# A change to a kernel

A Trainium2 kernel in raw Bass. Each change is traced through the code before it is run; then its result is given, and at the end why.

## The inputs

From the reference program:

~~~python
D_MODEL = 1024
BATCH = 1
SEQ = 512
DEPTH = 2
N_MIXERS = 2
RMS_EPS = 1e-6
L2_EPS = 1e-6
GDN_HEADS = 8
GDN_DK = 128
GDN_DV = 128
GDN_CONV = 4
GDN_CHUNK = 64
GDN_QK_WIDTH = GDN_HEADS * GDN_DK
GDN_V_WIDTH = GDN_HEADS * GDN_DV
GDN_IN_WIDTH = 2 * GDN_QK_WIDTH + 2 * GDN_V_WIDTH + 2 * GDN_HEADS
DIL_GROUPS = ((128, 1), (512, 4), (2048, 16))
N_DIL_GROUPS = 3
DIL_HEADS_PER_GROUP = 8
DIL_HEAD_DIM = 64
DIL_TOTAL_HEADS = N_DIL_GROUPS * DIL_HEADS_PER_GROUP
DIL_IN_WIDTH = 3 * DIL_TOTAL_HEADS * DIL_HEAD_DIM
DIL_OUT_WIDTH = DIL_HEADS_PER_GROUP * DIL_HEAD_DIM
ALIBI_MAX_BIAS = 8.0
FFN_HIDDEN = -(-8 * D_MODEL // (3 * 256)) * 256
GRID_W = 64
CTX_LEN = 256
HEAD_DIM = 64
NA_HEADS = 6
NA_WIN_R = 8
NA_WIN_C = 16
SG_GROUPS = 4
SG_CHUNK = 128
GQA_Q_HEADS = 6
GQA_KV_HEADS = 2
Q_BLOCK = 128
ROPE_THETA = 10000.0
D_A = NA_HEADS * HEAD_DIM
D_B = SG_GROUPS * HEAD_DIM
D_C = GQA_Q_HEADS * HEAD_DIM
D_MIX = D_A + D_B + D_C
D_KV_C = GQA_KV_HEADS * HEAD_DIM
N_MOD = 6
def setup_inputs(seed=0):
    out = dict(first_inputs(seed))
    for name, value in second_inputs(seed + 1).items():
        if name != "x":
            out[name + "_2"] = value
    return out
def setup_inputs(seed=0):
    import zlib
    import numpy as np
    out = dict(_drawn_inputs(seed))
    spreads = {}
    factors = {'norm_mix': 4.924,
     'norm_ffn': 4.906,
     'gdn_norm_w': 8.0,
     'dil_q_norm': 8.0,
     'dil_k_norm': 8.0,
     'b_mod_2': 3.411,
     'rpb_2': 40.598,
     'b_s_2': 31.312,
     'g_sgu_2': 31.084,
     'g_q_2': 8.0,
     'g_k_2': 8.0,
     'g_out_2': 8.0}
    for name, (base, spread) in spreads.items():
        noise = np.random.default_rng([zlib.crc32(name.encode()), seed]).standard_normal(out[name].shape)
        drawn = base * np.exp(spread * noise) if base else spread * noise
        out[name] = jnp.asarray(drawn.astype(out[name].dtype))
    for name, factor in factors.items():
        out[name] = (out[name] * factor).astype(out[name].dtype)
    return out
~~~

## The kernel

This version passes the check below. Parts that the changes do not touch are left out, as marked.

~~~python
from contextlib import ExitStack
from functools import partial
import numpy as np
import concourse.bass as bass
from concourse import mybir
F32 = mybir.dt.float32
F32R = mybir.dt.float32r
ALU = mybir.AluOpType
ACT = mybir.ActivationFunctionType
AX = mybir.AxisListType.X
M, A_, SUB = ALU.mult, ALU.add, ALU.subtract
S, LC, D = 512, 256, 1024
# ... lines 13 to 20 left out
C_C, C_BMOD, C_GQ, C_GK, C_GOUT, C_LN, C_BS = 133, 149, 245, 247, 249, 265, 329
# ... lines 22 to 79 left out
class Book:
    def __init__(self):
        self.begin(True)
        self.stands = {}
# ... lines 84 to 89 left out
    def at(self, *name):
        if self.counting and name not in self.stands:
            return None, 0
        return self.stands[name]
class Lane:
    def __init__(self, book, sem):
        self.book, self.sem, self.n = book, sem, 0
    def done(self, *name):
        self.n += 16
        self.book.stands[name] = (self.sem, self.n)
        return self.sem, 16
    def also(self, *name):
        self.book.stands[name] = (self.sem, self.n)
class Eng:
    def __init__(self, book, sem):
        self.book, self.sem = book, sem
    def begin(self, e):
        self.e, self.n, self.seen, self.table = e, 0, {}, None
    def done(self, *name):
        self.n += 1
        self.book.note(name, self.sem, self.n)
        return self.sem, 1
    def mark(self, *name):
        self.book.note(name, self.sem, self.n)
    def wait_ge(self, sem, n):
        if n and self.seen.get(id(sem), 0) < n:
            self.seen[id(sem)] = n
            self.e.wait_ge(sem, n)
class Ring:
    def __init__(self, tiles):
        self.tiles = tiles
        self.slot = {}
        self.begin()
# ... lines 123 to 133 left out
        before, self.held[s] = self.held[s], name
        self.slot[name] = s
        return self.tiles[s], before
    def of(self, *name):
        return self.tiles[self.slot.get(name, 0)]
class Piece:
    def __init__(self, tag, n, load, col, kt, width, streams, final, evac, tok=False, fourth=False):
        self.tag, self.n, self.load, self.col, self.kt, self.width = tag, n, load, col, kt, width
        self.streams, self.final, self.evac, self.tok, self.fourth = streams, final, evac, tok, fourth
# ... lines 143 to 153 left out
        return (2, self.width) if self.tok else (self.kt, 128)
class Stream:
# ... lines 156 to 166 stand in the diff
        order = [s for s, x in enumerate(head[0].streams) if x][::-1]
# ... lines 168 to 180 stand in the diff
            continue
        if i + 2 < len(pieces):
            yield "split", pieces[i + 2], 0, 0
        if p.tok:
# ... lines 185 to 192 stand in the diff
                for s, x in enumerate(p.streams):
                    for q in range(x.n // 128):
                        yield "evac", p, q, s
            continue
        for s, x in enumerate(p.streams):
# ... lines 198 to 206 stand in the diff
        self.gain, self.key, self.h, self.hi, self.lo = gain, key, h, hi, lo
        self.J = 4 if gain is not None else 2
class Place:
    def __init__(self, wz, g5, g5s, cb, cbr, cbf, ct, rt):
        self.wz, self.g5, self.g5s, self.cb, self.cbr, self.cbf, self.ct, self.rt = wz, g5, g5s, cb, cbr, cbf, ct, rt
def build(nc, a, out):
    ctx = ExitStack()
    with ctx:
# ... lines 215 to 218 left out
        def view(v, shape):
            if len(shape) == 2:
                v = v.rearrange("p (a b) -> p a b", a=shape[0])
            elif len(shape) == 3:
# ... lines 223 to 229 left out
        SQ_ = [sb(f"SQ{i}", [128, 512]) for i in range(2)]
        RR_ = [sb(f"RR{i}", [128, 512]) for i in range(2)]
# ... lines 232 to 255 left out
        at = book.at
# ... lines 257 to 264 left out
        PS = Ring(banks)
        SQ, RR = Ring(SQ_), Ring(RR_)
# ... lines 267 to 299 left out
        def activate(o, i, fn, **kw):
            if fn in (ACT.Exp, ACT.Ln) and act.table != "log":
                act.e.preload_act_table_set("natural_log_exp_and_others")
                act.table = "log"
            elif fn in (ACT.Silu, ACT.Gelu_apprx_tanh, ACT.Sigmoid):
                act.table = "other"
            return act.e.activation(o, i, fn, **kw)
        def act_square(src, n, *name):
            q, before = SQ.take(*name)
            if before:
                act.wait_ge(*at("sq read", *before))
            activate(q[:, 0:n], src, ACT.Square).then_inc(*act.done("square", *name))
        def pe_square(k, count, n, mat, *name):
            ps = PS.of(*name) if k else bank(*name)
            pe.wait_ge(*at("square", *name, k))
            pe.e.matmul(ps[:, 0:n], mat, SQ.of(*name, k)[:, 0:n], start=(k == 0),
                        stop=(k == count - 1)).then_inc(*pe.done("sq read", *name, k))
# ... lines 317 to 356 left out
        def columns(tag, c0, c1, kt, streams, evac):
            out_ = []
            for c in range(c0, c1, 512):
                w = min(512, c1 - c)
                out_ += [Piece(tag, (c - c0) // 128 + j, (tag, (c - c0) // 512), j, kt, 128, streams,
                               j == w // 128 - 1, evac) for j in range(w // 128)]
            return out_
        def by_tokens(tag, width, streams, evac, fourth=False):
# ... lines 365 to 372 left out
        def product_name(p, n, s):
            return "product", p.tag, n, s
# ... lines 375 to 384 left out
        def pe_products(pieces, wh, lead=1, between={}, idle={}):
# ... lines 386 to 389 left out
            for what, p, n, s in steps(pieces, lead):
# ... lines 391 to 414 left out
                for k in range(p.kt):
                    for g in group:
                        t = pe_tile(g, s, PS.of(*product_name(g, g.n, s)), k)
                        if k == p.kt - 1:
                            t.then_inc(*pe.done(*product_name(g, g.n, s)))
# ... lines 420 to 432 left out
        def pe_token_products(p, hi, lo):
            c, before = p.n, {}
            tiles = [(s, q, x) for s, x in enumerate(p.streams) for q in range(x.n // 128)]
            if c == 0:
                for s, q, x in tiles:
                    before[q, s] = PS.take(*product_name(p, q, s))[1]
                    PS.keep(*product_name(p, q, s))
            for m, (s, q, x) in enumerate(tiles):
                name = product_name(p, q, s)
# ... lines 442 to 454 left out
                elif m == len(tiles) - 1:
                    t.then_inc(*pe.done("tokens", p.tag, c))
        def act_split(p, wh):
# ... lines 458 to 462 left out
            activate(hi, p.pick(ring[WSLOT.of(p.load)]), ACT.Copy).then_inc(*act.done("w hi", p.tag, p.n))
# ... lines 464 to 468 left out
        def act_products(pieces, wh, ahead=0, lead=1, taken=(), behind={}):
            for what, p, n, s in steps(pieces, lead):
                if what == "split" and p not in pieces[:ahead]:
                    act_split(p, wh)
                    if pieces.index(p) in behind:
# ... lines 474 to 485 stand in the diff
                    p.evac.pool(n, s, PS.of(*product_name(p, n, s)), product_name(p, n, s))
        def rows_of(v, kt):
            return [v[:, k, :] for k in range(kt)]
# ... lines 489 to 495 stand in the diff
                ps = bank(tag)
                pe.wait_ge(*at("sq read", tag, 6))
                pe.e.matmul(ps, ones, total, start=True, stop=False)
                pe.wait_ge(*at("square", tag, 7))
                pe.e.matmul(ps, ones, SQ.of(tag, 7)[:, 0:S], start=False, stop=True).then_inc(*pe.done("sq read", tag, 7))
                pe.mark("sum", tag)
            def on_act(n, s, ps, name):
                act.wait_ge(*at("x", tag, n))
                if n:
                    act_square(X[:, n, :], S, tag, n)
                else:
                    activate(total, X[:, 0, :], ACT.Square).then_inc(*act.done("square", tag, 0))
# ... lines 508 to 530 stand in the diff
        GR_ = [[[view(ru(24576 + 2048 * b + 1024 * p, 1024), (2, S)) for p in range(2)] for b in range(2)],
               [[view(ru(28672 + 1024 * b + 512 * p, 512), (2, LC)) for p in range(2)] for b in range(2)]]
        HT = [view(U[:, 24576:28672], (8, S)), view(U[:, 28672:30720], (8, LC))]
# ... lines 534 to 560 left out
        def act_ffn_w_in(tag, c, ps=(0, 1)):
            for p in ps:
                act.wait_ge(*at("filled", (tag, "in", c)))
                if c:
                    act.wait_ge(*at("wi read", tag, c - 1, p))
                activate(WI[p][0], ffn_in_half(tag, c, p, ring), ACT.Copy).then_inc(*act.done("wi hi", tag, c, p))
        def dve_ffn_w_in(tag, c, ps=(0, 1), final=True):
            for p in ps:
                dve.wait_ge(*at("wi hi", tag, c, p))
                dve.e.tensor_tensor(WI[p][1], ffn_in_half(tag, c, p, ring), WI[p][0], SUB).then_inc(
                    *dve.done("wi lo", tag, c, p))
            if final:
                dve.mark("ring read", (tag, "in", c))
        def act_ffn_w_out(tag, c):
# ... lines 575 to 579 left out
            activate(WO(c)[0], ffn_out_half(tag, c, ring), ACT.Copy).then_inc(*act.done("wo hi", tag, c))
# ... lines 581 to 600 left out
        def pe_ffn_in(tag, ns, c, between, idle):
# ... lines 602 to 607 left out
            for i, group in enumerate(groups):
# ... lines 609 to 617 left out
                for k in range(8):
                    for j, s, p in group:
# ... lines 620 to 627 left out
                        if k == 7:
                            t.then_inc(*pe.done("product", "ffn", tag, c, j, s, p))
# ... lines 630 to 758 left out
        def act_ffn1(tag, before, then=None, early=None, mid={}):
# ... lines 760 to 764 left out
        def pool_ffn1(tag, before, mid={}):
# ... lines 766 to 771 left out
        def dve_ffn1(tag, before, l, then=None, early=None, mid={}, last=None):
# ... lines 773 to 874 left out
        def pe_stat(N, P, s, p, square=None):
# ... lines 876 to 1250 left out
            dve.e.tensor_reduce(z, groups, AX, A_).then_inc(*dve.done("ps", "mod", l, c, "turn"))
# ... lines 1252 to 1255 left out
        def mods_at(step, first=0):
# ... lines 1257 to 1262 left out
        GC, BT, EG, KB, GL, TL, CD = (arena(o_ + 32 * n, 4, 8) for n in range(7))
# ... lines 1264 to 1273 left out
        q, k_, v, vb, kbe, ktl, DT, Xb, AT, qk = (arena(o, 4, 512) for o in bufs)
# ... lines 1275 to 1317 left out
        def gates():
            def on_act(n, s, ps, name):
# ... lines 1320 to 1327 left out
            def on_dve(n, s, ps, name):
# ... lines 1329 to 1344 left out
        def pe_gates_turned():
# ... lines 1346 to 1352 left out
            t.then_inc(*pe.done("gates turned"))
        def dve_gates_turned():
            ps, pb = PS.of("gates turned"), PS.of("beta turned")
            dve.wait_ge(*at("gates turned"))
            dve.e.tensor_copy(GC.rearrange("p a b -> p (a b)"), ps[:, 0:32]).then_inc(*dve.done("gc"))
            dve.mark("ps", "gates turned")
            dve.e.tensor_copy(BT.rearrange("p a b -> p (a b)"), pb[:, 0:32]).then_inc(*dve.done("bt"))
# ... lines 1360 to 1363 left out
        def dve_key_gates():
            dve.wait_ge(*at("eg"))
            dve.wait_ge(*at("bt"))
            dve.e.tensor_tensor(KB, EG, BT, M).then_inc(*dve.done("kb"))
# ... lines 1368 to 1372 left out
        def c4(z, h):
            return z[:, h, :].rearrange("p (a b) -> p a b", a=4)
        def p4(ps):
            return ps[:, :].rearrange("p (a b) -> p a b", a=4)
        def sl4(z, h, c):
            return z[:, h, c * 128:(c + 1) * 128]
        def hs4(z, h):
            return z[:, h * 128:(h + 1) * 128]
# ... lines 1381 to 1396 left out
        def conv_evac(tag, hg, w, dst):
            def on_act(n, s, ps, name):
# ... lines 1399 to 1402 left out
                activate(c[:, 3:515], ps, ACT.Copy).then_inc(*act.done("conv in", *name))
                activate(dst[:, n, :], ps, ACT.Copy, scale=col(C_CONV + 4 * (w * 8 + hg * 4 + n) + 3)).then_inc(
                    *act.done("ps", *name))
                act_heads(hg, 4 * w + n)
            def on_pool(n, s, ps, name):
                if conv_before(name):
                    pool.wait_ge(*at("conv read", *conv_before(name)))
                pool.e.memset(CV.of(*name)[:, 0:3], 0.0).then_inc(*pool.done("conv edge", *name))
                pool_heads(hg, 4 * w + n)
            def on_dve(n, s, ps, name):
# ... lines 1413 to 1421 left out
            def on_pe(n, s, ps, name):
# ... lines 1423 to 1457 left out
        def act_keys_decayed(hg, c):
            h0 = hg * 4
            act.wait_ge(*at("kb"))
            act.wait_ge(*at("k turned", hg, c))
            for h in range(4):
# ... lines 1463 to 1468 stand in the diff
            if hg == 0 and i == 5:
                pe_gates_turned()
# ... lines 1471 to 1480 left out
            if 8 <= i <= 11:
# ... lines 1482 to 1484 left out
                for c in range(4):
                    t = pe.e.matmul(hs4(ps, c), sl4(k_, h, c), sl4(Xb, h, c), start=True, stop=True)
# ... lines 1487 to 1489 left out
                for c in range(4):
                    t = pe.e.matmul(hs4(ps, c), sl4(k_, h, c), sl4(q, h, c), start=True, stop=True)
                t.then_inc(*pe.done("kq", hg, h))
        def dve_heads(hg, i):
# ... lines 1494 to 1497 left out
            if 6 <= i <= 9:
# ... lines 1499 to 1501 left out
                dve.e.tensor_copy(GL[:, :, hh], p4(ps)[:, :, 127]).then_inc(*dve.done("g last", hg, h))
                for c in range(4):
                    dve.e.tensor_scalar(sl4(DT, h, c), hs4(ps, c), GC[:, c, hh:hh + 1], 0.0, SUB, ALU.min).then_inc(
# ... lines 1505 to 1529 left out
        def pool_heads(hg, i):
# ... lines 1531 to 1536 left out
            if 7 <= i <= 10:
# ... lines 1538 to 1540 left out
                pool.e.tensor_tensor(c4(DT, h), c4(DT, h), GM[:, 7:8, :].broadcast_to([128, 4, 128]), M).then_inc(
# ... lines 1542 to 1595 left out
        def act_o_hi(n):
            act.wait_ge(*at("gdn out", 1, n))
            activate(OH[1][0][:, n, :], OH[1][2][:, n, :], ACT.Copy).then_inc(*act.done("x hi", "o gdn", 4 + n))
# ... lines 1599 to 1603 left out
        def pe_gdn(hg):
            pe_products(qkv_pieces(hg), WHG[hg], 2 - hg, {}, {} if hg else {0: 22})
            for c in range(4):
                ps = bank("k turned", hg, c)
                pe.wait_ge(*at("k beta", hg, 3))
                tp([(hs4(ps, h), sl4(k_, h, c)) for h in range(4)]).then_inc(*pe.done("k turned", hg, c))
            for c in range(4):
                ps = bank("v turned", hg, c)
                pe.wait_ge(*at("silu", hg, 11))
                tp([(hs4(ps, h), sl4(v, h, c)) for h in range(4)]).then_inc(*pe.done("v turned", hg, c))
# ... lines 1614 to 1656 left out
            for p in z[2:4]:
# ... lines 1658 to 1661 left out
                t.then_inc(*pe.done(*product_name(p, p.n, 0)))
# ... lines 1663 to 1666 left out
        def pe_z_part(z, i):
# ... lines 1668 to 1673 left out
            if i % 4 == 3:
                t.then_inc(*pe.done(*product_name(p, p.n, 0)))
# ... lines 1676 to 1680 left out
        def pe_masked(hg, n, h):
            ps = bank("mask", hg, n, h)
            if n == 0:
                pe.wait_ge(*at("ak", hg, h))
                tp([(hs4(ps, c), sl4(AT, h, c)) for c in range(4)]).then_inc(*pe.done("mask", hg, n, h))
                return
            pe.wait_ge(*at("t", hg, n - 1, h))
            for c in range(4):
                t = pe.e.matmul(hs4(ps, c), sl4(AT, h, c), sl4(T, h, c), start=True, stop=True)
            t.then_inc(*pe.done("mask", hg, n, h))
        def pe_level(hg, n, h):
# ... lines 1692 to 1695 left out
            if n == 0:
                tp([(hs4(ps, c), sl4(Xb, h, c)) for c in range(4)]).then_inc(*pe.done("level tt", hg, n, h))
                return
            pe.wait_ge(*at("tt", hg, n - 1, h))
            for c in range(4):
                t = pe.e.matmul(hs4(ps, c), sl4(Xb, h, c), sl4(TT, h, c), start=True, stop=True)
            t.then_inc(*pe.done("level tt", hg, n, h))
        def pe_turn(hg, n, h):
            ps = bank("t turned", hg, n, h)
            pe.wait_ge(*at("tt", hg, n, h))
            tp([(hs4(ps, c), sl4(TT, h, c)) for c in range(4)]).then_inc(*pe.done("t turned", hg, n, h))
        def act_gdn(hg):
            gdn_ready(act, hg)
            act_products(qkv_pieces(hg), WHG[hg], 2, 2 - hg)
            act_keys_decayed(hg, 0)
            act_keys_decayed(hg, 1)
# ... lines 1712 to 1717 stand in the diff
                for h in range(4):
                    act.wait_ge(*at("t turned", hg, n, h))
                    activate(T[:, h, :], PS.of("t turned", hg, n, h), ACT.Copy).then_inc(
                        *act.done("ps", "t turned", hg, n, h))
                    act.mark("t", hg, n, h)
            for h in range(4):
                act.wait_ge(*at("w", hg, h))
                activate(W[:, h, :], PS.of("w", hg, h), ACT.Copy, scale=-1.0).then_inc(*act.done("ps", "w", hg, h))
                act.mark("w neg", hg, h)
            for c in range(4):
                act.wait_ge(*at("v new", hg, c))
                activate(VN(c), PS.of("v new", hg, c), ACT.Copy).then_inc(*act.done("ps", "v new", hg, c))
                act.mark("vn", hg, c)
                act.wait_ge(*at("o", hg, c))
                activate(oraw[:, :, c * 128:(c + 1) * 128], p4(PS.of("o", hg, c)), ACT.Copy).then_inc(
# ... lines 1733 to 1736 left out
        def dve_gdn(hg):
# ... lines 1738 to 1741 left out
            bc = lambda z, c: z[:, c, h0:h0 + 4].unsqueeze(2).broadcast_to([128, 4, 128])
            dve.wait_ge(*at("q decayed", hg, 3))
            for c in range(4):
                dve.wait_ge(*at("tail", hg))
# ... lines 1746 to 1755 stand in the diff
                if i + 1 < len(steps_):
                    dve_masked(hg, *steps_[i + 1])
# ... lines 1758 to 1760 left out
            for c in range(3):
# ... lines 1762 to 1765 left out
                else:
# ... lines 1767 to 1770 left out
                    for h in range(4):
                        dve.e.scalar_tensor_tensor(hs4(SS(c + 1), h), hs4(SS(c), h), CD[:, c, h0 + h:h0 + h + 1],
                                                   hs4(ps, h), M, A_).then_inc(*dve.done("state part", hg, c + 1, h))
# ... lines 1774 to 1776 left out
        def dve_masked(hg, n, h):
# ... lines 1778 to 1780 left out
            dve.e.tensor_tensor(c4(Xb, h), p4(PS.of("mask", hg, n, h)), GM[:, n:n + 1, :].broadcast_to([128, 4, 128]),
                                M).then_inc(*dve.done("ps", "mask", hg, n, h))
            dve.mark("masked", hg, n, h)
            if n == 0:
                idb = ident.unsqueeze(1).broadcast_to([128, 4, 128])
                dve.wait_ge(*at("masked", hg, n, h))
                dve.wait_ge(*at("v turned", hg, 3))
                dve.e.tensor_tensor(c4(T, h), idb, c4(Xb, h), SUB).then_inc(*dve.done("t", hg, n, h))
        def dve_level(hg, n, h):
# ... lines 1790 to 1793 left out
            dve.e.tensor_tensor(c4(TT, h), c4(TT, h) if n else idb, p4(PS.of("level tt", hg, n, h)), SUB).then_inc(
# ... lines 1795 to 1824 left out
        DI, BI = arena(18432, 512), [arena(18944 + 512 * n, 512) for n in range(4)]
# ... lines 1826 to 1842 left out
        def head_norm(dst, g, scale, eps):
            def on_pe(n, s, ps, name):
# ... lines 1845 to 1847 left out
                pe.wait_ge(*at("sq read", "head", name, 0))
                pe.e.matmul(ps, BONES, hi, start=True, stop=False)
                pe.e.matmul(ps, BONES, lo, start=False, stop=True).then_inc(*pe.done("sum", "head", name))
# ... lines 1851 to 1856 stand in the diff
                pool.wait_ge(*at("square", "head", name, 0))
                if before:
                    pool.wait_ge(*at("sum", *before))
                pool.e.tensor_copy(hi, SQ.of("head", name, 0)[:, :]).then_inc(*pool.done("square hi", "head", name))
            def on_dve(n, s, ps, name):
                hi, lo = SPLIT.of("head", name)
# ... lines 1863 to 1873 stand in the diff
                activate(VD[:, n, c * 512:(c + 1) * 512], ps[:, 0:512], ACT.Copy).then_inc(*act.done("ps", *name))
            return Evac(act=on_act)
        def dil_pieces():
            out_ = columns("dil q", 0, 1536, 8, [h_dil], head_norm(QD, col(C_DQ), 1.0, e64))
            out_ += columns("dil k", 0, 1536, 8, [h_dil], head_norm(KD, col(C_DK), 1.0 / 64, e1))
# ... lines 1879 to 1905 left out
        def pe_dil_turn(p):
            b0 = dil_from(p) // 128
            for e in range(2):
                ps = bank("dil", p, e, "turn")
                pe.wait_ge(*at("dil exp", p, e))
                tp([(hs4(ps, b), hs4(LD[p % 3][e], b)) for b in range(b0, 4)]).then_inc(*pe.done("dil turned", p, e))
# ... lines 1912 to 1924 left out
        def dve_dil_top(p):
            (i, hs), c0 = dil_step(p), dil_from(p)
            for e, h in enumerate(hs):
# ... lines 1928 to 1930 left out
                if p > 2:
                    dve.wait_ge(*at("dil turned", p - 3, e))
                for g, (a0, a1) in enumerate(((c0, 256), (256, 512))):
                    dve.e.tensor_tensor_reduce(LD[p % 3][e][:, a0:a1], ps[:, a0:a1], BI[h % 4][:, a0:a1], 1.0,
                                               0.0 - 3e38, A_, ALU.max, m[:, g:g + 1]).then_inc(
# ... lines 1936 to 1948 left out
        def act_dil_p(p):
            a0 = dil_from(p)
            for e in range(2):
                act.wait_ge(*at("dil turned", p, e))
                if p > 1:
                    act.wait_ge(*at("dil value", p - 2))
                activate(PD[p % 2][e][:, a0:512], PS.of("dil", p, e, "turn")[:, a0:512], ACT.Copy).then_inc(
# ... lines 1956 to 1965 left out
        def pe_dil_meet(z, step):
            if step == 0:
                ps = bank("dil meet", z, 0)
                pe.wait_ge(*at("dil exp", 8 * z + 7, 1))
                tp([(fourth(ps[0:8, :], i), SD[z][:, i, 1, :, :].rearrange("p b c -> p (b c)")) for i in range(4)]
                   ).then_inc(*pe.done("dil meet", z, 0))
            elif step == 1:
                ps = bank("dil meet", z, 1)
                pe.wait_ge(*at("dil row", z, 0))
                tp([(ps[:, 8 * j:8 * j + 8], ROWS_[0:8, 128 * j:128 * j + 128]) for j in range(4)]).then_inc(
                    *pe.done("dil meet", z, 1))
            elif step == 2:
                ps = bank("dil meet", z, 2)
                pe.wait_ge(*at("dil weights", z))
                tp([(ps[0:4, 128 * j:128 * j + 128], SC_[z][:, j, 1, :]) for j in range(4)]).then_inc(
                    *pe.done("dil meet", z, 2))
            else:
                ps = bank("dil meet", z, 3)
                pe.wait_ge(*at("dil row", z, 1))
                tp([(ps[:, 4 * i:4 * i + 4], fourth(ROWS_[0:4, :], i)) for i in range(4)]).then_inc(
                    *pe.done("dil meet", z, 3))
        def dve_dil_meet(z, step):
            ps = PS.of("dil meet", z, step)
            dve.wait_ge(*at("dil meet", z, step))
            if step == 0:
                dve.e.tensor_copy(ROWS_[0:8, :], ps[0:8, :]).then_inc(*dve.done("ps", "dil meet", z, 0))
                dve.mark("dil row", z, 0)
            elif step == 1:
                p2 = ps[:, 0:32].rearrange("p (j b c) -> p j b c", j=4, b=2)
                own = SD[z][:, :, 0, :, :]
                dve.e.tensor_copy(SB_[z], p2).then_inc(*dve.done("ps", "dil meet", z, 1))
                dve.wait_ge(*at("ps", "dil meet", z, 1))
                dve.e.tensor_tensor(SN_[z], own[:, :, 0, :], SB_[z][:, :, 0, :], ALU.min).then_inc(
                    *dve.done("dil least", z))
                dve.wait_ge(*at("dil least", z))
                dve.e.tensor_tensor(SC_[z][:, :, 0, :], SN_[z], own[:, :, 0, :], SUB).then_inc(*dve.done("dil d", z, 0))
                dve.e.tensor_tensor(SC_[z][:, :, 1, :], SN_[z], SB_[z][:, :, 0, :], SUB).then_inc(*dve.done("dil d", z, 1))
                dve.wait_ge(*at("dil e", z))
                dve.e.tensor_tensor(SN_[z], SC_[z][:, :, 0, :], own[:, :, 1, :], M).then_inc(*dve.done("dil s", z, 0))
                dve.e.tensor_tensor(SI_[z], SC_[z][:, :, 1, :], SB_[z][:, :, 1, :], M).then_inc(*dve.done("dil s", z, 1))
                dve.wait_ge(*at("dil s", z, 1))
                dve.e.tensor_tensor(SN_[z], SN_[z], SI_[z], A_).then_inc(*dve.done("dil den", z))
                dve.wait_ge(*at("dil den", z))
                dve.e.reciprocal(SI_[z], SN_[z]).then_inc(*dve.done("dil rden", z))
                dve.wait_ge(*at("dil rden", z))
                dve.e.tensor_tensor(SC_[z], SC_[z], SI_[z].unsqueeze(2).broadcast_to([128, 4, 2, 4]), M).then_inc(
                    *dve.done("dil weights", z))
            elif step == 2:
                dve.e.tensor_copy(ROWS_[0:4, :], ps[0:4, :]).then_inc(*dve.done("ps", "dil meet", z, 2))
                dve.mark("dil row", z, 1)
            else:
                dve.e.tensor_copy(SC_[z][:, :, 1, :], ps[:, 0:16].rearrange("p (a b) -> p a b", a=4)).then_inc(
                    *dve.done("ps", "dil meet", z, 3))
                dve.mark("dil weights there", z)
        def act_dil_meet(z):
            act.wait_ge(*at("dil d", z, 1))
            activate(SC_[z], SC_[z], ACT.Exp).then_inc(*act.done("dil e", z))
        def dil_weigh(eng, z, i, part):
            o = OD[:, i, part, 256 * z:256 * z + 256].rearrange("p (a b) -> p a b", a=4)
            eng.e.tensor_tensor(o, o, SC_[z][:, i, part, :].unsqueeze(2).broadcast_to([128, 4, 64]), M).then_inc(
                *eng.done("dil weighed", z, i, part))
        def pe_dil_join(f):
            z = f // 2
            ps = bank("dil o", f)
            for i in range(4):
                pe.wait_ge(*at("dil weighed", z, i, 0))
                pe.e.matmul(hs4(ps, i), OD[:, i, 0, f * 128:(f + 1) * 128], ident, start=(i == 0), stop=False)
            for i in range(4):
                pe.wait_ge(*at("dil weighed", z, i, 1))
                t = pe.e.matmul(fourth(ps, i), OD[:, i, 1, f * 128:(f + 1) * 128], ident, start=False, stop=(i == 3))
            t.then_inc(*pe.done("dil o", f))
        def pe_dil():
# ... lines 2038 to 2041 left out
            for p in range(19):
                for c, half in MODS_0:
                    if MODS_0[c, half] == p:
                        pe_mod(0, c, half)
                if p < 16:
# ... lines 2047 to 2062 stand in the diff
            act_parts("h dil", d_hi, d_src, (1, 3, 5, 7), ("h", "rms dil"))
            act.e.dma_start(DI, a["kc"][:, K_DIL:K_DIL + N_DIL]).then_inc(*lane("di").done("di"))
            act_products(dil_pieces(), WHD, 2, 2)
# ... lines 2066 to 2070 left out
            for p in range(18):
                if p % 4 == 1 and p < 13:
                    for h in (p // 2 + 2, p // 2 + 3):
                        if p > 4:
                            act.wait_ge(*at("dil max", p - 2, 1, 1))
# ... lines 2076 to 2085 stand in the diff
            for g, (o0, o1) in enumerate(((0, 256), (256, 384), (384, 512))):
                slope = float(2.0 ** (-8.0 * (g * 8 + h + 1) / 24))
                activate(BI[h % 4][:, o0:o1], DI[:, o0:o1], ACT.Copy, scale=slope).then_inc(
                    *act.done("bias part", "dil", h, g))
            act.mark("bias", "dil", h)
        def dve_dil():
            dve.wait_ge(*at("end", "ffn 0", "pe"))
            dve_rms_parts("rms dil", C_NMIX + 8, "h dil", d_hi, d_lo, d_src)
# ... lines 2094 to 2132 stand in the diff
        def dve_dil_weights():
            for p in dil_pieces()[0:2]:
                dve_split(p, WHD)
        f_hi, f_lo, _ = part_views(2048, 0, 4, S)
# ... lines 2137 to 2145 stand in the diff
            pe_products(dil_out_pieces(), WHDO, 2)
            pe.mark("end", "dil out", "pe")
        def act_dil_out():
            for p in dil_out_pieces()[0:2]:
                act_split(p, WHDO)
            for j in range(4):
                act.wait_ge(*at("dil o", j))
                activate(f_hi[:, j, :], PS.of("dil o", j), ACT.Copy).then_inc(*act.done("x hi", "o dil", j))
            act_products(dil_out_pieces(), WHDO, 2, 2)
        def dve_dil_out():
            for p in dil_out_pieces()[0:2]:
# ... lines 2157 to 2162 left out
            dve_products(dil_out_pieces(), WHDO, 2, 2)
# ... lines 2164 to 2215 left out
        def gated(l, g, ready, N, then={}):
            def on_dve(n, s, ps, name):
# ... lines 2218 to 2220 left out
                dve.e.scalar_tensor_tensor(x, ps[:, 0:NS2[s]], MODS[l][:, 8 * g + n, s:s + 1], x, M, A_).then_inc(
# ... lines 2222 to 2232 left out
        def store(dsts, scale=1.0):
            def on_act(n, s, ps, name):
                act.wait_ge(*at(*name))
                activate(dsts[s][:, n, :], ps[:, 0:dsts[s].shape[2]], ACT.Copy, scale=scale).then_inc(
                    *act.done("ps", *name))
            return Evac(act=on_act)
        def store_queries(n, s, ps, name):
# ... lines 2240 to 2242 left out
            activate(QA[:, n, :].rearrange("p (j r c) -> p j r c", j=4, r=8),
                     ps.rearrange("p (r j c) -> p j r c", r=8, j=4), ACT.Copy, scale=0.125).then_inc(
                *act.done("ps", *name))
        def store_gelu(dsts):
            def on_act(n, s, ps, name):
# ... lines 2248 to 2251 left out
        def turned(l):
# ... lines 2253 to 2256 left out
            def on_pe(n, s, ps, name):
# ... lines 2258 to 2265 left out
            def on_act(n, s, ps, name):
# ... lines 2267 to 2269 left out
            def on_dve(n, s, ps, name):
# ... lines 2271 to 2290 left out
        def in_pieces(l):
            both, qs = streams(l)
# ... lines 2293 to 2643 left out
        def act_back(l, k):
            for s in range(2 - l):
                act.wait_ge(*at("back", l, k, s))
                activate(MGv[s][2][:, k, :], PS.of("back", l, k, s)[:, 0:NS2[s]], ACT.Copy,
                         scale=col(C_GOUT + 8 * l + k)).then_inc(*act.done("ps", "back", l, k, s))
# ... lines 2649 to 2818 left out
        def o_pieces(l, pe_then={}, act_then={}, dve_then={}):
            N, P, ready = N_POST[l], P_O, ("y", ("ln mix", 1)) if l else ("alpha x",)
            def on_pe(n, s, ps, name):
# ... lines 2822 to 2827 left out
            def on_act(n, s, ps, name):
# ... lines 2829 to 2831 left out
            evac = Evac(pe=on_pe, act=on_act, dve=gated(l, 2, ready, N, dve_then))
# ... lines 2833 to 2899 left out
        def pe_ffn2(l):
            N, tag, ns = N_POST[l], ("ffn2", l), NS2[:2 - l]
            def second():
# ... lines 2903 to 2920 left out
        def act_ffn2(l):
# ... lines 2922 to 2943 left out
            def weights():
# ... lines 2945 to 2975 left out
                dve.e.scalar_tensor_tensor(x, ps, MODS[l][:, 40 + m, s:s + 1], x, M, A_).then_inc(*dve.done("ps", *name))
# ... lines 2977 to 3014 left out
        def act_end():
# ... lines 3016 to 3021 left out
            for k in range(8):
                act.wait_ge(*at("rank", N_END.tag, 0, k))
                activate(X[:, k, :], PS.of("rank", N_END.tag, 0, k)[:, 0:S], ACT.Copy).then_inc(
# ... lines 3025 to 3069 left out
        def act_program():
# ... lines 3071 to 3080 left out
            act_ffn1("ffn 1", "dil out", None, None, mid)
# ... lines 3082 to 3087 left out
        def dve_program():
# ... lines 3089 to 3093 left out
            dve_ffn1("ffn 0", "gdn out", 0, "rms dil", dve_dil_weights)
# ... lines 3095 to 3098 left out
            dve_ffn1("ffn 1", "dil out", 1, None, None, mid, dve_in_last(0))
# ... lines 3100 to 3105 left out
        def pool_program():
# ... lines 3107 to 3109 left out
            pool_gdn_norm()
            pool_gdn(0)
            pool_gdn(1)
# ... lines 3113 to 3119 stand in the diff
                pool_mix(l)
                pool_o(l)
# ... lines 3122 to 3212 left out
~~~

## The check

Each version is built for the chip and then run in the instruction-level simulator with its race detector on. The run must end, and the outputs must be finite and agree with the reference within bounds. A version can fail by a data race, a semaphore race, a deadlock, NaN or inf, wrong values, a read of memory that it has not written, or a refusal by the build. The simulator fills memory that was never written with NaN and refuses most reads of bytes that still belong to an earlier tile.

## Change 1, to the kernel above

~~~diff
--- before.py
+++ after.py
@@ -156,11 +156,16 @@
     def __init__(self, key, hi, lo, n):
         self.key, self.hi, self.lo, self.n = key, hi, lo, n
 class Evac:
-    def __init__(self, pe=None, act=None, dve=None, pool=None):
-        self.pe, self.act, self.dve, self.pool = pe, act, dve, pool
+    def __init__(self, pe=None, act=None, dve=None, pool=None, second=None):
+        self.pe, self.act, self.dve, self.pool, self.second = pe, act, dve, pool, second
 def steps(pieces, lead=1):
     for p in pieces[0:max(2, lead)]:
         yield "split", p, 0, 0
+    def both(x):
+        yield from x
+        for lag in x:
+            if lag[1].evac.second:
+                yield "second", *lag[1:]
     lags, i0 = [], 0
     if lead > 1:
         i0, head = lead, pieces[:lead]
@@ -168,13 +173,13 @@
         for s in order[:-1]:
             for p in head:
                 yield "product", p, p.n, s
-                yield from lags
+                yield from both(lags)
                 lags = [("evac", p, p.n, s)]
         for p in head:
             yield "product", p, p.n, order[-1]
         for p in pieces[max(2, lead):lead + 2]:
             yield "split", p, 0, 0
-        yield from lags
+        yield from both(lags)
         lags = [("evac", p, p.n, order[-1]) for p in head]
     for i, p in enumerate(pieces):
         if i < i0:
@@ -185,8 +190,8 @@
             for lag in lags:
                 yield "hold", *lag[1:]
             yield "product", p, 0, 0
+            yield from both(lags)
             for lag in lags:
-                yield lag
                 yield "let go", *lag[1:]
             lags = []
             if p.n == 3:
@@ -198,9 +203,9 @@
             if x is None:
                 continue
             yield "product", p, p.n, s
-            yield from lags
+            yield from both(lags)
             lags = [("evac", p, p.n, s)]
-    yield from lags
+    yield from both(lags)
 class Norm:
     def __init__(self, tag, streams, ready, scale, shift, gain=None, key=None, h=None, hi=None, lo=None):
         self.tag, self.streams, self.ready, self.scale, self.shift = tag, streams, ready, scale, shift
@@ -474,12 +479,16 @@
                         behind[pieces.index(p)]()
                 elif what == "evac" and p.evac.act and (p.tag, n, s) not in taken:
                     p.evac.act(n, s, PS.of(*product_name(p, n, s)), product_name(p, n, s))
+                elif what == "second" and p.evac.second.act:
+                    p.evac.second.act(n, s, PS.of(*product_name(p, n, s)), product_name(p, n, s))
         def dve_products(pieces, wh, ahead=0, lead=1):
             for what, p, n, s in steps(pieces, lead):
                 if what == "split" and p not in pieces[:ahead]:
                     dve_split(p, wh)
                 elif what == "evac" and p.evac.dve:
                     p.evac.dve(n, s, PS.of(*product_name(p, n, s)), product_name(p, n, s))
+                elif what == "second" and p.evac.second.dve:
+                    p.evac.second.dve(n, s, PS.of(*product_name(p, n, s)), product_name(p, n, s))
         def pool_products(pieces, lead=1):
             for what, p, n, s in steps(pieces, lead):
                 if what == "evac" and p.evac.pool:
@@ -489,7 +498,7 @@
         def dve_add_x(n, s, ps, name):
             dve.wait_ge(*at(*name))
             dve.e.tensor_tensor(X[:, n, :], X[:, n, :], ps, A_).then_inc(*dve.done("ps", *name))
-        def add_x(tag, total, act_too={}, dve_too={}, on_pool_too=False):
+        def add_x(tag, total, act_too={}, dve_too={}):
             def on_pe(n, s, ps, name):
                 if n < 7:
                     return
@@ -508,23 +517,17 @@
                 if n in act_too:
                     act_too[n]()
             def on_dve(n, s, ps, name):
-                dve_add_x(n, s, ps, name)
-                dve.mark("x", tag, n)
-                if n > 1 and not on_pool_too:
+                if n > 1:
                     dve.wait_ge(*at("square", tag, n - 1))
                     if n > 2:
                         dve.wait_ge(*at("sq read", tag, n - 2))
                     dve.e.tensor_tensor(total, total, SQ.of(tag, n - 1)[:, 0:S], A_).then_inc(
                         *dve.done("sq read", tag, n - 1))
+                dve_add_x(n, s, ps, name)
+                dve.mark("x", tag, n)
                 if n in dve_too:
                     dve_too[n]()
-            def on_pool(n, s, ps, name):
-                if 0 < n < 7:
-                    pool.wait_ge(*at("square", tag, n))
-                    if n > 1:
-                        pool.wait_ge(*at("sq read", tag, n - 1))
-                    pool.e.tensor_tensor(total, total, SQ.of(tag, n)[:, 0:S], A_).then_inc(*pool.done("sq read", tag, n))
-            return Evac(pe=on_pe, act=on_act, dve=on_dve, pool=on_pool if on_pool_too else None)
+            return Evac(pe=on_pe, act=on_act, dve=on_dve)
         HR = [[view(ru(o, 4096), (8, S)) for o in (0, 4096)],
               [view(ru(o, 2048), (8, LC)) for o in (8192, 10240)]]
         WR = [[ru(12288 + 4096 * i + 2048 * p, 2048) for p in range(2)] for i in range(3)]
@@ -1463,6 +1466,14 @@
                 activate(hs4(kbe[:, c, :], h), hs4(PS.of("k turned", hg, c), h), ACT.Copy,
                          scale=KB[:, c, h0 + h:h0 + h + 1]).then_inc(*act.done("k beta decayed", hg, c, h))
             act.mark("k beta decayed", hg, c)
+        def act_values_weighed(hg):
+            act.wait_ge(*at("bt"))
+            for c in range(4):
+                act.wait_ge(*at("v turned", hg, c))
+                for h in range(4):
+                    activate(hs4(vb[:, c, :], h), hs4(PS.of("v turned", hg, c), h), ACT.Copy,
+                             scale=BT[:, c, hg * 4 + h:hg * 4 + h + 1]).then_inc(*act.done("v weighed", hg, c, h))
+                act.mark("ps", "v turned", hg, c)
         def pe_heads(hg, i):
             if 2 <= i <= 9:
                 pe_square(0, 1, 512, ones, "l2", hg, i - 2)
@@ -1712,6 +1723,7 @@
             act_heads(hg, 12)
             act_keys_decayed(hg, 2)
             act_keys_decayed(hg, 3)
+            act_values_weighed(hg)
             for p in z_pieces(hg)[0:3]:
                 act_split(p, WHZ[hg])
             for n in range(1, 6):
@@ -1746,10 +1758,6 @@
                 dve.wait_ge(*at("k beta decayed", hg, c))
                 dve.e.tensor_tensor(c4(ktl, c), p4(PS.of("k turned", hg, c)), bc(TL, c), M).then_inc(
                     *dve.done("ps", "k turned", hg, c))
-            for c in range(4):
-                dve.wait_ge(*at("v turned", hg, c))
-                dve.e.tensor_tensor(c4(vb, c), p4(PS.of("v turned", hg, c)), bc(BT, c), M).then_inc(
-                    *dve.done("ps", "v turned", hg, c))
             steps_ = [(n, h) for n in range(7) for h in range(4)]
             dve_masked(hg, *steps_[0])
             for i, (n, h) in enumerate(steps_):
@@ -1851,6 +1859,7 @@
             def on_act(n, s, ps, name):
                 act.wait_ge(*at(*name))
                 act_square(ps, 512, "head", name, 0)
+            def on_act_second(n, s, ps, name):
                 act_rstd(512, scale, eps, "head", name)
             def on_pool(n, s, ps, name):
                 (hi, lo), before = SPLIT.take("head", name)
@@ -1863,11 +1872,12 @@
                 dve.wait_ge(*at("square hi", "head", name))
                 dve.e.tensor_tensor(lo, SQ.of("head", name, 0)[:, :], hi, SUB).then_inc(
                     *dve.done("sq read", "head", name, 0))
+            def on_dve_second(n, s, ps, name):
                 dve.wait_ge(*at("rstd", "head", name))
                 dve.e.scalar_tensor_tensor(dst[:, n, :], ps, g, RR.of("head", name)[:, :], M, M).then_inc(
                     *dve.done("ps", *name))
                 dve.mark("rr read", "head", name)
-            return Evac(pe=on_pe, act=on_act, dve=on_dve, pool=on_pool)
+            return Evac(pe=on_pe, act=on_act, dve=on_dve, pool=on_pool, second=Evac(act=on_act_second, dve=on_dve_second))
         def store_vd(c):
             def on_act(n, s, ps, name):
                 act.wait_ge(*at(*name))
@@ -2047,16 +2057,18 @@
                     pe_dil_scores(p)
                 if 0 <= p - 2 < 16:
                     pe_dil_turn(p - 2)
+                if p >= 17:
+                    pe_dil_meet(1, p - 17)
                 if p >= 3:
                     pe_dil_values(p - 3)
                 if 10 <= p < 14:
                     pe_dil_meet(0, p - 10)
-                if p == 17:
-                    pe_dil_meet(1, 0)
-            for step in (1, 2, 3):
-                pe_dil_meet(1, step)
-            for f in range(4):
-                pe_dil_join(f)
+            pe_dil_join(0)
+            pe_dil_meet(1, 2)
+            pe_dil_join(1)
+            pe_dil_meet(1, 3)
+            pe_dil_join(2)
+            pe_dil_join(3)
         def act_dil():
             act_rstd(S, 1.0 / D, e1, "rms dil")
             act.wait_ge(*at("end", "ffn 0", "pe"))
@@ -2076,10 +2088,10 @@
                         act_dil_bias(h)
                 if p >= 2:
                     act_dil_p(p - 2)
+                if p == 12:
+                    act_dil_meet(0)
                 if p < 16:
                     act_dil_exp(p)
-                if p == 12:
-                    act_dil_meet(0)
             act_dil_meet(1)
         def act_dil_bias(h):
             act.wait_ge(*at("di"))
@@ -2094,39 +2106,38 @@
             dve_products(dil_pieces(), WHD, 2, 2)
             dve.mark("end", "dil in", "dve")
             for p in range(19):
+                if 11 <= p < 15:
+                    dve_dil_meet(0, p - 11)
                 for c, half in MODS_0:
                     if MODS_0[c, half] == p:
                         dve_mod(0, c, half)
                 if p < 16:
                     dve_dil_top(p)
+                if p >= 17:
+                    dve_dil_meet(1, p - 17)
                 if p >= 3:
                     dve_dil_out_of(p - 3)
-                if 11 <= p < 15:
-                    dve_dil_meet(0, p - 11)
-                if p == 17:
-                    dve_dil_meet(1, 0)
-            for step in (1, 2, 3):
-                dve_dil_meet(1, step)
-                if step == 1:
-                    dve.wait_ge(*at("dil weights", 1))
-                    for i in range(4):
-                        dil_weigh(dve, 1, i, 0)
+            dve_dil_meet(1, 2)
+            dve.wait_ge(*at("dil out", 15))
+            dve.wait_ge(*at("dil weights", 1))
+            for i in range(4):
+                dil_weigh(dve, 1, i, 0)
+            dve_dil_meet(1, 3)
+            dve.wait_ge(*at("dil weights there", 1))
+            for i in range(4):
+                dil_weigh(dve, 1, i, 1)
         def pool_dil():
             pool.wait_ge(*at("end", "ffn 0", "pe"))
             pool_parts("h dil", d_hi, d_src, (0, 2, 4, 6), ("h", "rms dil"))
             pool.e.tensor_copy(BONES, bones).then_inc(*pool.done("head ones"))
             pool_products(dil_pieces(), 2)
             pool.wait_ge(*at("dil out", 7))
-            for z in range(2):
-                pool.wait_ge(*at("dil weights", z))
-                if z == 0:
-                    for i in range(4):
-                        dil_weigh(pool, z, i, 0)
-                pool.wait_ge(*at("dil weights there", z))
-                for i in range(4):
-                    dil_weigh(pool, z, i, 1)
-        def pool_dil_out():
-            pool_products(dil_out_pieces(), 2)
+            pool.wait_ge(*at("dil weights", 0))
+            for i in range(4):
+                dil_weigh(pool, 0, i, 0)
+            pool.wait_ge(*at("dil weights there", 0))
+            for i in range(4):
+                dil_weigh(pool, 0, i, 1)
         def act_dil_weights():
             for p in dil_pieces()[0:2]:
                 act_split(p, WHD)
@@ -2137,9 +2148,8 @@
         o_dil = Stream("o dil", rows_of(f_hi, 4), rows_of(f_lo, 4), S)
         WHDO = wh_ring(UX)
         def dil_out_pieces():
-            return columns("dil out w", 0, 1024, 4, [o_dil], add_x(
-                "ffn 1", DI, {1: lambda: act_ffn_w_in("ffn 1", 0, [0]), 4: lambda: act_ffn_w_in("ffn 1", 0, [1])},
-                {1: lambda: dve_ffn_w_in("ffn 1", 0, [0], False), 4: lambda: dve_ffn_w_in("ffn 1", 0, [1])}, True))
+            return columns("dil out w", 0, 1024, 4, [o_dil], add_x("ffn 1", DI, {7: lambda: act_ffn_w_in("ffn 1", 0)},
+                                                                   {7: lambda: dve_ffn_w_in("ffn 1", 0)}))
         def sp_dil_out():
             fill_columns("dil out w", a["dil_w_out"], 4)
         def pe_dil_out():
@@ -3113,7 +3123,6 @@
             pool_gdn_out()
             pool_ffn1("ffn 0", "gdn out")
             pool_dil()
-            pool_dil_out()
             pool_ffn1("ffn 1", "dil out", pool_ctx_mid())
             for l in range(2):
                 pool_in(l)
~~~

### Trace

Step 1. Hunks in order.
- `Evac` gains `second`; `steps` emits lags through `both`: all "evac", then "second" for evacs that have one.
- In the token branch "let go" now follows all the evacs.
- ACT and DVE product loops handle "second".
- `add_x` loses its Pool path; DVE adds the square into `total` (DI for dil out) before `dve_add_x`.
- `act_values_weighed` writes `vb` on ACT from the four "v turned" banks; the DVE loop goes.
- `head_norm` is split: rstd and the final multiply become seconds (SQ, RR, product banks).
- `pe_dil`, `act_dil`, `dve_dil`, `pool_dil` reorder the meets, weighing and joins (ROWS_, SC_, OD, banks).
- `dil_out_pieces` moves the ffn weight splits to n = 7; `pool_dil_out` goes.

Step 2. `both(x)` yields each `("evac", p, n, s)`, then `"second", *lag[1:]`, four fields as the consumers unpack. `pool_products` tests only "evac". `pe_products` shows only the product body; its dispatch, 391 to 414, is left out, so how it skips "second" cannot be read. The name `both` is defined before its first use.

Step 3. Head norm, lead 2. With one stream, `lags` holds the first two pieces.
- ACT: square 0, square 1, rstd 0, rstd 1.
- DVE: lo 0, lo 1, multiply 0, multiply 1.
- Pool: hi 0, hi 1. PE: sum 0, sum 1.

Could the two squares collide? `SQ_` has two tiles, and `act_square` waits "sq read" of the earlier holder, so piece 2 waits for lo 0, which no longer sits behind multiply 0. Square 1 depends on product 1 only. Rstd 0 needs sum 0, which needs hi and lo 0, both ahead of it. RR also has two tiles. Later trips carry one lag: evac then second, the old instruction order. At the first v token piece, after its "product", the last k lag gets both parts, then "let go". The multiply still waits "rstd" and still releases `("ps", *name)`. No cycle.

Step 4. `add_x` on DVE. At n = 2 it waits square 1; the ACT count also covers square 0, which wrote `total`. At n = 3 it waits square 2 and sq read 1, the same-engine RAW on `total`. At n = 7 it waits square 6 and sq read 5, adds, and posts sq read 6, for which PE waits before `pe.e.matmul(ps, ones, total...)`.
Can the new order block? Square n needs x n and sq read n-2. DVE posts sq read n-2 during n-1, and x n-1 before it asks for square n-1. For n = 7: sq read 5 at n = 6. Square 7 is consumed by PE alone. It closes.

Step 5. Removed `on_pool_too`: the printed caller drops the argument. The gdn out caller is left out, so nothing is claimed of it. Pool now enters `pool_ffn1("ffn 1", "dil out", ...)` without the dil-out additions; its body is left out, though it still receives "dil out".

Step 6. ffn weights at n = 7. ACT: square 7, then `act_ffn_w_in` waits "filled" and writes both WI halves. DVE: x 7, then waits "wi hi" for each half. ACT needs only x 7, already issued, so no loop. `final=True` marks the ring read after both halves. WI is written later than before, which weakens no WAR.

Step 7. `act_values_weighed`. Slice c, h: `vb[:, c, h*128:...]` from PSUM at `hs4`, scaled by `BT[:, c, hg*4+h]`, a [128,1] pointer: the same product as `bc(BT, c)`. ACT may read PSUM and take a pointer scale. `at("bt")` covers BT.
Who waits for `vb`? The only printed old completion name was `("ps", "v turned", hg, c)`; `act.mark` records it after the four activations, so bank release and any reader by that name follow ACT. A PE reader relying on the final T also follows: T copies come later on ACT, after `act_values_weighed`, in a FIFO.
WAR for hg = 1: "v turned" of hg 1 is issued after `pe_gdn(0)`, and the Trainium skill's TensorE page has matmuls complete in program order, so the wait covers earlier PE reads of `vb`.
Does the removed DVE wait matter? `dve_masked` at n = 0 keeps its own wait on "v turned" 3 before T. The offsets in `bufs` are left out.
Bank pressure: k and v turned can fill eight banks; mask 0 needs DVE's ktl, which needs ACT's decayed keys, placed before the values. No cycle.

Step 8. Dil meets for z = 0. DVE p = 12 now starts with meet(0,1), which waits "dil e" from ACT. ACT p = 12 runs `act_dil_p(10)`, then `act_dil_meet(0)`, then exp 12. Had the ACT call stayed behind exp 12, top 12 would sit behind the meet and hang; both were moved. `act_dil_p(10)` needs PE turn 10, which follows scores 12. Their banks, eight allocations back, go to about p = 11 scores and turn 9, released by DVE top 11 and ACT p = 11, not by anything behind DVE's meet. `pe_mod` at the same p is left out, so whether it blocks on DVE is not visible. DVE p = 11, 13 and 14 each wait on a meet PE issued one trip earlier.

Step 9. z = 1. PE p = 17: turn 15, meet 0, values 14; p = 18: meet 1, values 15. DVE p = 17: meet 0, out 14; p = 18: meet 1, out 15. PE meet 1 waits "dil row" 1,0 from DVE p = 17, ahead of out 14. DVE meet 1 waits "dil e", which ACT issues after `act_dil_p(15)`; that needs turn 15 and value 13. All earlier. Then PE join 0 needs only Pool's z = 0 weighing; meet 2 needs "dil weights" 1; join 1; meet 3 needs DVE's row copy; joins 2 and 3 need DVE's weighing, now under DVE's semaphore.
OD: DVE waits "dil out" 15 before rescaling, so its own writes are complete. SC_ part 1 is rewritten in meet 3 after PE meet 3, later in PE order than meet 2's read. ROWS_ is rewritten only after meet 1 was waited for. The joins' four banks need no release by later joins.

Step 10. Does anything start too early? ACT's meet(1) formerly followed values 15; now "dil d" 1,1 precedes values 15, so `act_dil_out`'s first splits into `wh_ring(UX)` may run while values 15 reads PD and VD. Where UX lies, and what `act_split` waits for, is left out; nothing printed shows an overlap. The f_hi writes wait "dil o" 0, which on PE follows values 15 and all scores.

Step 11. No printed line yields a certain fault. The riskiest new access is ACT's write of `vb`, closed by the wait on "v turned" and the mark `("ps", "v turned", hg, c)`. Unclosed remainder, among others: the place of UX, the hidden dispatch of "second", the hidden gdn caller, the hidden `pe_mod`. The forecast is a pass, with a race as the likeliest alternative.

Verdict before the run: it passes the check (chance of passing: 72 in 100).

### Result

The version passed the check.

## Why change 1 passed

A near version failed with a data race:

~~~text
RaceCondition: Single-core race (core 0)
READ(U_55) without proper synchronization with prior op WRITE(U_55) which is DVE instruction #910, but this READ is only synchronized with DVE instructions through #909.
Prior Instruction I-19935 : DVE TensorCopy wait:S[pe_result]>=625 out=[dt.float32@U_55_set+30592:[[37392, 128], [64, 2], [512, 2], [1, 64]]] in=[dt.float32@ps1_set:[[512, 128], [1, 256]]]  update:S[dve_result]++1
Current Instruction I-19942 : DVE TensorTensor out=[dt.float32@U_55_set+30464:[[37392, 128], [1, 256]]] in=[dt.float32@U_55_set+30464:[[37392, 128], [1, 256]], dt.float32@U_55_set+31992:[[37392, 128], [1, 4], [0, 64]]] op=AluOpType.mult  update:S[dve_result]++1
~~~

From that version to this one:

~~~diff
--- before.py
+++ after.py
@@ -2119,4 +2119,5 @@
                     dve_dil_out_of(p - 3)
             dve_dil_meet(1, 2)
+            dve.wait_ge(*at("dil out", 15))
             dve.wait_ge(*at("dil weights", 1))
             for i in range(4):
~~~

The easiest place to break is the z = 1 weighing on DVE. In the passing kernel `dve_dil_meet(1, 1)` ran after the loop, so "dil weights" 1 got a DVE count above every output of `dve_dil_out_of(15)`. The weighing's wait on that name therefore covered those writes as well. The change moves meet 1 to p = 18, ahead of `dve_dil_out_of(15)`, so the same wait now stops at a smaller count.

`dve.wait_ge(*at("dil out", 15))` restores the cover, and the near version differs only by lacking it. Its message fits: a DVE TensorCopy from PSUM (#910) writes U_55 from 30592, and a DVE multiply of 256 elements reads from 30464, synchronised only through #909. They share 30592 to 30719, 128 elements. The message does not name the functions; `dve_dil_out_of(15)` and `dil_weigh(dve, 1, i, 0)` are likely.

The deciding rule is in the message and on the Trainium skill's VectorE page: queue order and DRAIN do not make a same-engine read-after-write safe. That page also measured that one intervening DVE op removes the stale read, and the ROWS_ copy of meet 2 stands between, so harm from the near version on a chip is unclear and not run.

The trace in hindsight. The forecast was right. Step 9 decided it: it named OD and the wait on "dil out" 15 before the rescaling. It did not say that "dil weights" 1 had carried that cover before meet 1 moved, and step 11 ranked `vb` as the riskiest access instead. Step 3 has one false clause: it says that lo 0 no longer sits behind multiply 0, but the old `on_dve` already issued lo 0 before multiply 0, and it is lo 1 that the split frees from multiply 0; its conclusion stands. Steps 2, 5, 8 and 10 left doubts on unprinted lines: the PE dispatch of "second", the gdn caller, `pe_mod` and bank spacing, and the place of UX. The pass settles these for the simulator only.

To carry over. When a producer is moved earlier on its own engine, check which older writes a later wait on it had covered by count; a same-engine reader of those writes that the producer now precedes then needs its own wait or an explicit drain, unless another wait already covers them.
